# A change to a kernel

A Trainium2 kernel in Tile. Each change is traced through the code before it is run; then its result is given, and at the end why.

## The inputs

From the reference program:

~~~python
D_MODEL = 1024
BATCH = 1
SEQ = 1024
DEPTH = 1
D_S5 = 512
S5_GROUP = 16
S5_GROUPS = D_S5 // S5_GROUP
S5_STATE = 64
D_HY = 512
HY_ORDER = 2
HY_SHORT = 3
HY_BANDS = 16
HY_EMB = 1 + 2 * HY_BANDS
HY_HIDDEN = 64
HY_FAST_DECAY = math.log(1e-2) / 0.3
HY_SLOW_DECAY = math.log(1e-2) / 1.5
N_DIRS = 2
N_BRANCH = 2
D_FF = -(-8 * D_MODEL // (3 * 256)) * 256
D_IN = D_S5 + (HY_ORDER + 1) * D_HY + N_BRANCH * D_MODEL
EPS = 1e-6
kernel_name = "hybrid_s5_hyena_gated_encoder_block"
~~~

The reference program's inputs, by name, type and shape:

~~~text
x: float32 [1, 1024, 1024]
c: float32 [1, 1024]
ada_w: float32 [1, 1024, 6144]
ada_b: float32 [1, 6144]
norm1_g: float32 [1, 1024]
norm2_g: float32 [1, 1024]
w_in: float32 [1, 1024, 4096]
s5_lam_re: float32 [1, 2, 32, 64]
s5_lam_im: float32 [1, 2, 32, 64]
s5_log_step: float32 [1, 2, 32]
s5_b_re: float32 [1, 2, 32, 64, 16]
s5_b_im: float32 [1, 2, 32, 64, 16]
s5_c_re: float32 [1, 2, 32, 16, 64]
s5_c_im: float32 [1, 2, 32, 16, 64]
s5_d: float32 [1, 512]
s5_glu_w: float32 [1, 512, 512]
s5_glu_b: float32 [1, 512]
hy_conv_w: float32 [1, 3, 1536]
hy_conv_b: float32 [1, 1536]
hy_ffn_w1: float32 [1, 33, 64]
hy_ffn_b1: float32 [1, 64]
hy_ffn_w2: float32 [1, 64, 64]
hy_ffn_b2: float32 [1, 64]
hy_ffn_w3: float32 [1, 64, 2048]
hy_ffn_b3: float32 [1, 2048]
hy_freq: float32 [1, 64]
hy_decay: float32 [1, 2048]
hy_bias: float32 [1, 2, 512]
w_branch_a: float32 [1, 512, 1024]
w_branch_b: float32 [1, 512, 1024]
w_out: float32 [1, 1024, 1024]
ffn_w_gu: float32 [1, 1024, 5632]
ffn_w_down: float32 [1, 2816, 1024]
final_g: float32 [1024]
~~~

## The kernel

This version passes the check below. Parts that the changes do not touch are left out, as marked.

~~~python
from contextlib import ExitStack
import numpy as np
import concourse.bass as bass
import concourse.tile as tile
from concourse import mybir
F32 = mybir.dt.float32
F32R = mybir.dt.float32r
I32 = mybir.dt.int32
ACTF = mybir.ActivationFunctionType
ALU = mybir.AluOpType
PSUM = bass.MemoryType.PSUM
DRAM = bass.MemoryType.DRAM
L = 1024
P = 128
MAGIC = 12582912.0
TWO_PI = 6.283185307179586
# ... lines 17 to 19 left out
def _round12(a):
    a32 = np.asarray(a, np.float32)
    b = a32.view(np.uint32).astype(np.uint64)
    lsb = (b >> 12) & 1
    b = ((b + 0x7FF + lsb) >> 12) << 12
    return b.astype(np.uint32).view(np.float32)
def _split_const(a):
    hi = _round12(a)
    return hi, _round12(np.asarray(a, np.float64) - hi.astype(np.float64))
def _slot_times():
    j = np.arange(P)
# ... lines 31 to 35 left out
def make_constants():
# ... lines 37 to 42 left out
    t = np.arange(P)[:, None]
    q = np.arange(P)[None, :]
# ... lines 45 to 49 left out
    k = np.arange(256)
    delta = pi * (2 * n + 1) / 2048
    phi = pi * (2 * n[:, None] + 1) / 512
    rot = np.stack([np.cos(phi * k), np.sin(phi * np.where(k == 0, 256, k))]) * np.cos(delta)[:, None]
    tiles = lambda a: a.reshape(2, 2, P, 256).transpose(2, 0, 1, 3).reshape(P, -1)
    dft = np.concatenate([tiles(rot), dct4(256), d2, a1, s2, s4, d2.T, s2.T, tiles(rot.transpose(0, 2, 1))], axis=1)
    hi, lo = _split_const(dft[:, :A5T_OFF])
    m = [2 * k[:P], (2 * k[:P] - 1) % 512, 2 * k[P:], 2 * k[P:] - 1]
    k = [2 * i + 1 for i in m]
    s = [(-1.0) ** i for i in m]
    m = np.concatenate(ts[:2])
    k += [2 * (2 * m[i * P:(i + 1) * P] + 1) for i in range(2)]
    s += [(-1.0) ** m[i * P:(i + 1) * P] for i in range(2)]
    k += [4 * (2 * np.arange(P) + 1), 8 * np.arange(P)]
    s += [np.ones(P), np.ones(P)]
    ph = pi * np.array(k) / 2048
    s = np.array(s)
    c1 = np.cos(ph) / 1024
    s1 = s * np.sin(ph) / 1024
    c2 = c1.copy()
    c1[7, 0] = 1.0 / 2048
    c2[7, 0] = 0.0
    c1b, s1b = c1[7].copy(), s1[7].copy()
    c1b[0], s1b[0] = 0.0, 1.0 / 2048
    tab = np.zeros((P, 64))
    tab[:, 0:8] = c1.T
    tab[:, 8:16] = s1.T
    tab[:, 16:24] = -c2.T
    tab[:, 24], tab[:, 25] = c1b, s1b
    t01 = np.arange(L + 1, dtype=np.float32) / np.float32(1023)
    for i in range(8):
        tab[:, 26 + i] = -t01[ts[i]]
        tab[:, 34 + i] = -t01[ts[i] + 1]
    tab[:, T_ROUND:T_ROUND + 2] = -1.0
    tab[65, T_ROUND] = tab[1, T_ROUND + 1] = 0.0
    tab[:, T_TAN:T_TAN + 2] = np.tan(delta).reshape(2, P).T
    tab[:, T_NTAN:T_NTAN + 2] = -tab[:, T_TAN:T_TAN + 2]
    tab[1:, T_E] = 1.0
    slot = np.concatenate(ts)
    bands = np.linspace(1e-4, 15, 16, dtype=np.float32)
    feats = np.zeros((33, 2 * L), np.float32)
    for s_ in range(2):
        tt = (slot + s_).astype(np.float32)
        ang = (np.float32(2.0 * np.pi) * tt[:, None] * bands[None, :] / np.float32(L)).astype(np.float32)
        feats[0, s_ * L:(s_ + 1) * L] = tt / np.float32(1023)
        feats[1:17, s_ * L:(s_ + 1) * L] = np.cos(ang).T
        feats[17:33, s_ * L:(s_ + 1) * L] = np.sin(ang).T
    return {
        "c_ident": np.eye(P, dtype=np.float32),
        "c_dft": dft.astype(np.float32),
        "c_dft_hi": hi.astype(np.float32),
# ... lines 101 to 107 stand in the diff
def bc(ap):
    return ap.bitcast(F32)
def split(E, src, hi, lo, lo_eng=None):
    E.nc.scalar.copy(hi, src)
    (lo_eng or E.nc.vector).tensor_tensor(out=lo, in0=src, in1=bc(hi), op=ALU.subtract)
def mm3(E, out, lhs, rhs, start, stop, shared=False):
    n = len(lhs)
    for i in range(n):
        (lh, ll), (rh, rl) = lhs[i], rhs[i]
        first, last = start and i == 0, stop and i == n - 1
        E.nc.tensor.matmul(out=out, lhsT=lh, rhs=rh, start=first, stop=False, skip_group_check=shared)
        E.nc.tensor.matmul(out=out, lhsT=lh, rhs=rl, start=False, stop=False, skip_group_check=shared)
        E.nc.tensor.matmul(out=out, lhsT=ll, rhs=rh, start=False, stop=last, skip_group_check=shared)
def rooms(pool, suffix=""):
    at = pool if callable(pool) else lambda tag: pool
    return lambda tag, shape, name=None, dt=F32, bufs=1: \
        at(tag + suffix).tile(shape, dt, tag=tag + suffix, name=name or tag, bufs=bufs)
def col(ap, i):
    return ap[:, i:i + 1]
def sin_reduced(E, pool, out, a, n):
    nc = E.nc
    k = E.cv.tile([P, n], F32, tag="hk", name="sin_k", bufs=2)
    nc.vector.tensor_scalar(out=k, in0=a, scalar1=1.0 / TWO_PI, scalar2=MAGIC, op0=ALU.mult, op1=ALU.add)
    nc.vector.tensor_scalar(out=k, in0=k, scalar1=MAGIC, scalar2=None, op0=ALU.subtract)
    for c in (C_HI, C_MID, C_LO):
        nc.vector.scalar_tensor_tensor(out=a, in0=k, scalar=-c, in1=a, op0=ALU.mult, op1=ALU.add)
    nc.scalar.activation(out=out, in_=a, func=ACTF.Sin)
def emit_mlp(E, fp, ps):
    nc = E.nc
    feat, w1, w2 = E.mlp_in
    fb = fp.tile([P, 2], F32, name="fb")
    freq = col(E.pf, PF_FR)
    nc.vector.tensor_scalar(out=fb, in0=E.pf[:, PF_FB:PF_FB + 2], scalar1=freq, scalar2=None, op0=ALU.mult)
    for t in range(2):
        c = slice(512 * t, 512 * t + 512)
        h = None
        for layer in range(2):
            a = fp.tile([P, 512], F32, tag="sin_a", name="sin_a", bufs=2)
            pt = ps.tile([P, 512], F32, tag="hps", name="hps", bufs=2)
            if layer == 0:
                for s in range(2):
                    nc.tensor.matmul(out=pt[64 * s:64 * s + 64], lhsT=w1,
                                     rhs=feat[:, s * L + 512 * t:s * L + 512 * t + 512], start=True, stop=True)
            else:
# ... lines 152 to 155 left out
        for s in range(2):
            r, z = slice(64 * s, 64 * s + 64), slice(64 - 64 * s, 128 - 64 * s)
            for out in (E.hid, E.hid1):
                nc.scalar.copy(out[r, s, c], h[r])
            nc.vector.tensor_tensor(out=E.hid[z, s, c], in0=h[r], in1=bc(E.hid[r, s, c]), op=ALU.subtract)
            nc.scalar.copy(E.hid1[z, s, c], E.ones[z, 0:1].to_broadcast([64, 512]))
def emit_filters(E):
    nc, d = E.nc, E.d
    sp = lambda: ps.tile([P, 2, 256], F32, tag="sp", name="sp", bufs=3)
    with ExitStack() as ctx:
        fp = ctx.enter_context(E.tc.tile_pool(name="flt", bufs=1, reuse_waits="tile"))
        ps = ctx.enter_context(E.tc.tile_pool(name="flt_ps", bufs=2, space=PSUM, reuse_waits="tile"))
        for o in range(2):
            for hf in range(2):
# ... lines 170 to 175 left out
                for s in range(2):
# ... lines 177 to 180 left out
                    nc.sync.dma_start(out=w3[z.start:z.start + 2, s], in_=d["hy_ffn_b3"][:, c].to_broadcast([2, 256]))
# ... lines 182 to 184 left out
                nc.sync.dma_start(out=dec, in_=src.to_broadcast([P, 2, 256]))
# ... lines 186 to 189 left out
                nc.scalar.copy(w3h, wd)
                nc.scalar.copy(w3r, w3)
# ... lines 192 to 194 left out
                nc.scalar.activation(out=dec, in_=dec, func=ACTF.Abs)
                ET = fp.tile([P, 8, 256], F32, tag="E", name="ET")
                OT = fp.tile([P, 8, 256], F32, tag="O", name="OT")
                for i in range(8):
# ... lines 199 to 204 left out
                    for s in range(2):
                        nc.scalar.activation(out=ex[:, s], in_=dec[:, s], func=ACTF.Exp,
                                             scale=col(E.tab, 26 + 8 * s + i))
# ... lines 208 to 216 left out
                for ft in (7, 6, 4, 5, 0, 1, 2, 3):
                    if ft >= 4:
                        pt = spectrum(E, sp, ft, parts)
                    elif ft % 2 == 0:
                        both = fp.tile([P, 2, 2, 256], F32, tag="ze", name="both")
                        spectrum_odd(E, sp, ft // 2, parts, [both[:, 0], both[:, 1]])
# ... lines 223 to 227 left out
                    for j in range(nk):
                        nc.scalar.activation(out=kt[:, j], in_=pt[:, 0], func=ACTF.Copy,
                                             scale=col(E.tab, combos[j][0]))
# ... lines 231 to 234 left out
def fold(E, room, Tc, Ts):
    nc = E.nc
    V, GP = nc.vector, nc.gpsimd
    one = Ts is Tc
# ... lines 239 to 243 left out
    def put(s, i, src, eng):
        if one:
            parts[s].append((src,))
        else:
            split(E, src, *parts[s][i], eng)
    def butterflies(T):
        ze = room("ze", [P, 4, 256])
        V.tensor_tensor(out=ze, in0=T[:, 0:4], in1=T[:, 7:3:-1], op=ALU.add)
        zo = T[:, 0:4]
        V.tensor_tensor(out=zo, in0=zo, in1=T[:, 7:3:-1], op=ALU.subtract)
        return ze, zo
    def even_c(ze, w):
        q = room("fq", [P, 2, 256])
        V.tensor_tensor(out=q, in0=ze[:, 0:2], in1=ze[:, 3:1:-1], op=ALU.add)
        V.tensor_tensor(out=w[:, 0:2], in0=ze[:, 0:2], in1=ze[:, 3:1:-1], op=ALU.subtract)
        GP.tensor_tensor(out=w[:, 2], in0=q[:, 0], in1=q[:, 1], op=ALU.subtract)
        GP.tensor_tensor(out=w[:, 3], in0=q[:, 0], in1=q[:, 1], op=ALU.add)
        put("even", 0, w, GP)
    def even_s(zo, w):
        q = room("fq", [P, 2, 256])
        V.tensor_tensor(out=q, in0=zo[:, 0:2], in1=zo[:, 3:1:-1], op=ALU.subtract)
        V.tensor_tensor(out=w[:, 1::-1], in0=zo[:, 0:2], in1=zo[:, 3:1:-1], op=ALU.add)
        GP.tensor_tensor(out=w[:, 2], in0=q[:, 0], in1=q[:, 1], op=ALU.add)
        GP.tensor_tensor(out=w[:, 3], in0=q[:, 0], in1=q[:, 1], op=ALU.subtract)
        put("even", 1, w, GP)
    def odd(i, z, w):
        if one:
# ... lines 271 to 273 left out
            GP.tensor_tensor(out=w[:, 0:2], in0=w[:, 0:2], in1=z[:, 0:2], op=ALU.add)
            GP.tensor_tensor(out=w[:, 2:4], in0=w[:, 2:4], in1=z[:, 3:1:-1], op=ALU.add)
# ... lines 276 to 297 left out
def transform(E, out, offs, rhs, start, stop, shared=False):
# ... lines 299 to 304 left out
        E.nc.tensor.matmul(out=out, lhsT=c32(E, offs[i]), rhs=rhs[i][0], start=start and i == 0,
                           stop=stop and i == n - 1, skip_group_check=shared)
def spectrum(E, sp, ft, parts):
    out = sp()
# ... lines 309 to 316 left out
def butterfly(E, out, a, b, special, eng):
# ... lines 318 to 322 left out
    else:
        for o, op in zip(out, (ALU.add, ALU.subtract)):
            eng.tensor_tensor(out=o, in0=a, in1=b, op=op)
def spectrum_odd(E, sp, k, parts, out):
    for m in range(2):
        pt = sp()
# ... lines 329 to 331 left out
        if m == 0:
            E.nc.scalar.copy(out[1], pt)
        else:
            butterfly(E, out, out[1], pt, k == 0, E.nc.vector)
def combine_even(E, room, inv, product):
# ... lines 337 to 341 left out
        bank = inv("EA")
# ... lines 343 to 347 left out
    nc.scalar.copy(m4, banks[1])
    m3 = room("t2", [P, 2, 256], "m3", bufs=2)
    nc.scalar.copy(m3, banks[0])
    G = [room("g", [P, 2, 256], "G", bufs=4) for _ in range(2)]
    nc.gpsimd.tensor_tensor(out=G[0], in0=m3, in1=m4, op=ALU.add)
    TT(out=G[1], in0=m3, in1=m4, op=ALU.subtract)
# ... lines 354 to 356 left out
        for bank, i in ((EC, 0), (ES, 1)):
# ... lines 358 to 362 left out
    for n in range(2):
        TT(out=ce[:, n], in0=EC[:, n], in1=G[n][:, 0], op=ALU.add)
        TT(out=ce[:, 3 - n], in0=G[n][:, 0], in1=EC[:, n], op=ALU.subtract)
        TT(out=so[:, 2 * n], in0=ES[:, 1 - n], in1=G[n][:, 1], op=ALU.add)
        TT(out=so[:, 3 - 2 * n], in0=ES[:, 1 - n], in1=G[n][:, 1], op=ALU.subtract)
    return ce, so
def combine_odd(E, room, inv, g, ce, so, y):
    V = E.nc.vector
    for i, z in enumerate((so, ce[:, 3::-1])):
        U, W = inv("U"), inv("W")
        for m, bank in enumerate((U, W)):
# ... lines 374 to 376 left out
        for out, own, other, t in ((z[:, 0:2], U, W, T_NTAN), (z[:, 3:1:-1], W, U, T_TAN)):
# ... lines 378 to 383 left out
    V.tensor_tensor(out=y[:, 0:4], in0=ce, in1=so, op=ALU.add)
    E.nc.gpsimd.tensor_tensor(out=y[:, 7:3:-1], in0=ce, in1=so, op=ALU.subtract)
def times_filter(E, room, X, o, hf, ft):
# ... lines 387 to 390 left out
    nc.vector.tensor_tensor(out=t2, in0=X[:, ::-1], in1=kt[:, 1:2].to_broadcast([P, 2, 256]), op=ALU.mult)
# ... lines 392 to 396 left out
    else:
        nc.vector.tensor_tensor(out=X, in0=X, in1=kt[:, 0:1].to_broadcast([P, 2, 256]), op=ALU.mult)
# ... lines 399 to 402 left out
def long_conv(E, room, inv, sp, T, o, hf, out):
    parts = fold(E, room, T, T)
    yield
    def even(ft):
        X = room("t1", [P, 2, 256], "X", bufs=2)
        E.nc.scalar.copy(X, spectrum(E, sp, ft, parts))
# ... lines 409 to 411 left out
    for k in range(2):
        X = [room("t1", [P, 2, 256], "X", bufs=2) for _ in range(2)]
        spectrum_odd(E, sp, k, parts, X)
# ... lines 415 to 422 left out
def hyena_half(E, room, ps, hf):
    nc = E.nc
    slots = lambda name: room("T", [P, 8, 256], name)
    inv = lambda name: ps.tile([P, 2, 256], F32, tag=f"inv{hf}", name=name, bufs=2)
    sp = lambda name="sp": ps.tile([P, 2, 256], F32, tag=f"sp{hf}", name=name)
    T, x1 = slots("T"), room("x", [P, 8, 256], "x1")
    nc.sync.dma_start(out=T, in_=E.vT[hf])
    nc.sync.dma_start(out=x1, in_=E.x1T[hf])
    y = yield from long_conv(E, room, inv, sp, T, 0, hf, lambda: slots("y"))
# ... lines 432 to 437 left out
    y = yield from long_conv(E, room, inv, sp, y, 1, hf, lambda: slots("yy"))
    for th in range(2):
        for c in range(2):
            pt = (inv if c or th else sp)("yT").rearrange("p a (b q) -> p (a b) q", q=P)
# ... lines 442 to 449 left out
def side_by_side(*gens):
    out, left = {}, dict(enumerate(gens))
# ... lines 452 to 460 left out
def emit_hyena(E, fill):
    nc, d = E.nc, E.d
    with ExitStack() as ctx:
        hp = [ctx.enter_context(E.tc.tile_pool(name=f"hy{i}", bufs=1, reuse_waits="tile")) for i in range(3)]
        where = {t: i for i, tags in enumerate(HY_ROOMS) for t in tags}
        room = [rooms(lambda tag: hp[where.get(tag, 2)], str(hf)) for hf in range(2)]
        ps = ctx.enter_context(E.tc.tile_pool(name="hy_ps", bufs=1, space=PSUM, reuse_waits="tile"))
        E.c32 = E.dft.tile([P, A5T_OFF], F32, tag="hi", name="c32")
        E.c32t = E.dft.tile([P, NCONST - A5T_OFF], F32, tag="lo", name="c32t")
# ... lines 470 to 472 left out
        at = E.tc.cur_priority
# ... lines 474 to 487 left out
def cmul(E, pool, out, a, b, shape, tag, eng=None, conj=False):
    eng = eng or E.nc.vector
    for k, op in enumerate((ALU.add, ALU.subtract) if conj else (ALU.subtract, ALU.add)):
        t = [pool.tile(shape, F32, tag=f"{tag}{i}", name=f"{tag}{i}") for i in range(2)]
        pairs = ((a[0], b[0]), (a[1], b[1])) if k == 0 else ((a[1], b[0]), (a[0], b[1]))
        for i in range(2):
            eng.tensor_tensor(out=t[i], in0=pairs[i][0], in1=pairs[i][1], op=ALU.mult)
        eng.tensor_tensor(out=out[k], in0=t[0], in1=t[1], op=op)
def s5_params(E, op, sp, ps):
    nc, d = E.nc, E.d
    V = nc.vector
    G = 32
    n = [0]
    scr = sp.tile([P, 56, G], F32, name="s5scr")
# ... lines 502 to 506 left out
        V.tensor_scalar(out=out, in0=a, scalar1=s1, scalar2=s2, op0=op0, op1=op1 or ALU.bypass)
# ... lines 508 to 510 left out
        V.tensor_tensor(out=out, in0=a, in1=b, op=op)
# ... lines 512 to 514 left out
        V.scalar_tensor_tensor(out=out, in0=a, scalar=s, in1=b, op0=op0, op1=op1)
# ... lines 516 to 522 left out
    def exp_parts(x):
# ... lines 524 to 531 left out
        tt(q, r, ALU.add, out=q)
        ts(k, 127.0, 8388608.0, ALU.add, ALU.mult, out=k)
        ki = sp.tile([P, G], I32, tag="ki", name="ki")
# ... lines 535 to 538 left out
    def load_t(name):
        raw = sp.tile([G, P], F32, tag="raw", name="raw", bufs=2)
        for s in range(2):
            nc.sync.dma_start(out=raw[:, 64 * s:64 * s + 64], in_=d[name][0, s])
        pt = ps.tile([P, G], F32, tag="tt", name="ptr", bufs=2)
        nc.tensor.transpose(pt, raw, E.ident[0:G, 0:G])
        o = new()
        nc.scalar.copy(o, pt)
# ... lines 547 to 549 left out
    for s in range(2):
        nc.sync.dma_start(out=ls[64 * s:64 * s + 64], in_=d["s5_log_step"][0, s:s + 1].to_broadcast([64, G]))
    sc, e = exp_parts(ls)
    step = tt(sc, e)
    tt(step, sc, ALU.add, out=step)
# ... lines 555 to 558 left out
    tt(em1, sc, ALU.add, out=em1)
# ... lines 560 to 568 left out
    stt(s, 1.0, h, ALU.add, ALU.mult, out=s)
# ... lines 570 to 576 left out
    num = tt(em1, m2, ALU.subtract)
    den = tt(lre, lre)
    t = tt(lim, lim)
    tt(den, t, ALU.add, out=den)
    V.reciprocal(den, den)
    cre, cim = new(), new()
    tt(num, lre, out=cre)
    tt(aim, lim, out=t)
    tt(cre, t, ALU.add, out=cre)
    tt(cre, den, out=cre)
    tt(aim, lre, out=cim)
    tt(num, lim, out=t)
    tt(cim, t, ALU.subtract, out=cim)
    tt(cim, den, out=cim)
    r8 = tt(mag, mag)
    tt(r8, r8, out=r8)
    tt(r8, r8, out=r8)
    w = ts(th, 1.0 / TWO_PI, 1536.0, ALU.mult, ALU.add)
    ts(w, 1536.0, op0=ALU.subtract, out=w)
    for c in (C_HI, C_MID, C_LO):
        stt(w, -c, th, out=th)
    wl = ts(th, 1.0 / TWO_PI)
    u8 = (ts(tt(s, s), -2.0, 1.0, ALU.mult, ALU.add), stt(s, 2.0, cc, ALU.mult, ALU.mult))
    for _ in range(3):
        sq = (new(), new())
        cmul(E, sp, sq, u8, u8, [P, G], "u8t")
        u8 = sq
    pw = [sp.tile([P, 9, G], F32, name=f"pw{i}") for i in range(2)]
    V.memset(pw[0][:, 0], 1.0)
    V.memset(pw[1][:, 0], 0.0)
    for i, a in enumerate((are, aim)):
        V.tensor_copy(pw[i][:, 1], a)
    for m in (1, 2, 4):
        b = [pw[i][:, m:m + 1].to_broadcast([P, m, G]) for i in range(2)]
        cmul(E, sp, [pw[i][:, m + 1:2 * m + 1] for i in range(2)], [pw[i][:, 1:m + 1] for i in range(2)], b,
             [P, m, G], f"pwt{m}_")
    ec = [op.tile([P, 9, G], F32, name=f"ec{i}") for i in range(2)]
    eb = [op.tile([P, 8, G], F32, name=f"eb{i}") for i in range(2)]
    f, b = slice(0, 64), slice(64, 128)
    ebt = [sp.tile([P, 8, G], F32, name=f"ebt{i}") for i in range(2)]
    for i in range(2):
        nc.scalar.copy(ec[i][f], pw[i][f])
        nc.scalar.copy(ec[i][b, 0], pw[i][b, 0])
        nc.scalar.copy(ec[i][b, 1:9], pw[i][b, 8:0:-1])
# ... lines 621 to 630 stand in the diff
    f, b = slice(0, 64), slice(64, 128)
    with ExitStack() as ctx:
        op = ctx.enter_context(E.tc.tile_pool(name="s5k", bufs=1, reuse_waits="tile"))
        ps = ctx.enter_context(E.tc.tile_pool(name="s5_ps", bufs=1, space=PSUM, reuse_waits="tile"))
        cs = op.tile([P, 8], F32, name="cs2")
        nc.scalar.activation(out=cs, in_=E.pf[:, PF_C:PF_C + 8], func=ACTF.Silu)
        nc.vector.tensor_copy(E.cs, cs)
# ... lines 638 to 644 stand in the diff
        V.memset(halfpi, float(np.pi / 2))
        dcol = op.tile([64, 8], F32, name="dcol")
        nc.sync.dma_start(out=dcol, in_=d["s5_d"][0].rearrange("(q r) -> r q", r=64))
        diag = op.tile([64, 16], F32, name="diag")
        V.tensor_copy(diag, E.ident[0:64, 0:16])
        for g in range(1, 4):
            V.tensor_tensor(out=diag, in0=diag, in1=E.ident[0:64, 16 * g:16 * g + 16], op=ALU.add)
        bz = [op.tile([P, 640], F32, name=f"bz{k}") for k in range(2)]
        W = P + 2
        xs = [op.tile([P, 4, W], F32, name=f"xs{k}") for k in range(2)]
        rd = op.tile([P, 4, W], F32, name="rd")
        for t in bz + xs + [rd]:
            GP.memset(t, 0.0)
        T = lambda tag, shape=None, bufs=1: sp.tile(shape or [P, 4, P], F32, tag=tag, name=tag, bufs=bufs)
# ... lines 659 to 671 stand in the diff
            pt = ps.tile([P, 2, 64], F32, tag="tt", name="tc", bufs=2)
            for i in range(2):
                nc.tensor.transpose(pt[:, i], craw[i], E.ident[0:64, 0:64])
            ct = T("ct", [P, 2, 64])
            nct = T("nct", [P, 2, 64])
            nc.scalar.copy(ct, pt)
            nc.scalar.mul(nct, pt, -1.0)
            cv = lambda ap, i: ap[:, i].rearrange("p (g c) -> p g c", g=4)
            CC = [T(f"cc{i}", [P, 4, 9, 16], 2) for i in range(2)]
            sh = [P, 4, 9, 16]
            for k, (c_, sgn) in enumerate(((ct, ALU.subtract), (nct, ALU.add))):
                tmp = [T(f"rt{i}", sh) for i in range(2)]
# ... lines 684 to 691 stand in the diff
            for i in range(2):
                pt = ps.tile([P, 4, P], F32, tag="tt", name="tt", bufs=2)
                for g in range(4):
                    nc.tensor.transpose(pt[:, g], Bw[i][:, g].rearrange("p t c -> p (t c)"), E.ident)
                bt = T(f"BT{i}")
                nc.scalar.copy(bt, pt)
                BT.append(bt)
            for k in range(2):
                for s in range(2):
                    r = slice(64 * s, 64 * s + 64)
                    o = bz[k][r, 64 * s:64 * s + 576].rearrange("p (q x) -> p q x", x=144)[:, :, 0:16]
                    nc.scalar.copy(o, Bb[k][r])
            kp = ps.tile([P, 9, 16], F32, tag="tt", name="kp", bufs=2)
            for g in range(4):
                for k in range(2):
                    nc.tensor.matmul(out=kp, lhsT=bz[k][:, P * g:P * g + P], rhs=CC[k][:, g],
                                     start=(g == 0 and k == 0), stop=(g == 3 and k == 1))
            Kt = T("Kt", [P, 9, 16])
            kb = T("kb", [64, 16])
            nc.scalar.copy(Kt, kp)
            nc.scalar.copy(kb, kp[b, 0])
            V.scalar_tensor_tensor(out=kb, in0=diag, scalar=dcol[:, q:q + 1], in1=kb, op0=ALU.mult, op1=ALU.add)
            V.tensor_tensor(out=Kt[f, 0], in0=kp[f, 0], in1=kb, op=ALU.add)
            line = E.klines[gs].rearrange("g c x -> (g c) x")
            nc.sync.dma_start(out=line[:, 112:240], in_=Kt[f, 0:8].rearrange("p i c -> p (i c)"))
            nc.sync.dma_start(out=line[:, 0:112], in_=Kt[b, 2:9].rearrange("p i c -> p (i c)"))
            D = T("D", bufs=2)
            for t in range(8):
                nc.sync.dma_start(out=D[16 * t:16 * t + 16],
                                  in_=E.klines[gs, :, 16 * (7 - t):16 * (7 - t) + P].rearrange("g c x -> c g x"))
            U = T("U", bufs=2)
            nc.sync.dma_start(out=U, in_=E.uS[gs].rearrange("g t c j -> (t c) g j"))
            J = lambda ap: ap[:, gs].unsqueeze(2).to_broadcast([P, 4, P])
            ph, kk, co, si = T("ph"), T("phk"), T("cos"), T("sin")
            for g in range(4):
                nc.scalar.activation(out=ph[:, g], in_=j8[:, 0], func=ACTF.Copy, scale=col(wh, 4 * q + g))
            V.tensor_scalar(out=kk, in0=ph, scalar1=MAGIC, scalar2=None, op0=ALU.add)
            V.scalar_tensor_tensor(out=ph, in0=kk, scalar=MAGIC, in1=ph, op0=ALU.subtract, op1=ALU.subtract)
            for g in range(4):
                V.scalar_tensor_tensor(out=ph[:, g], in0=j8[:, 0], scalar=col(wl, 4 * q + g), in1=ph[:, g],
                                       op0=ALU.mult, op1=ALU.subtract)
            nc.scalar.activation(out=kk, in_=ph, func=ACTF.Abs)
# ... lines 734 to 747 stand in the diff
                V.tensor_tensor(out=p[0], in0=bu[i], in1=co, op=ALU.mult)
                V.tensor_tensor(out=p[1], in0=bu[1 - i], in1=si, op=ALU.mult)
                V.tensor_tensor(out=xs[i][:, :, 1:P + 1], in0=p[0], in1=p[1], op=sgn)
            S = [T(f"S{i}", [P, 4, W]) for i in range(2)]
            fl = lambda ap: ap.rearrange("p g j -> p (g j)")
# ... lines 753 to 761 stand in the diff
                p = [beside[:, 2 * (q % 2) + k] if i else T(f"rt{k}") for k in range(2)]
                eng.tensor_tensor(out=p[0], in0=S[0][:, :, 1:P + 1], in1=(co, si)[i], op=ALU.mult)
                eng.tensor_tensor(out=p[1], in0=S[1][:, :, 1:P + 1], in1=(si, co)[i], op=ALU.mult)
                eng.tensor_tensor(out=M[i], in0=p[0], in1=p[1], op=sgn)
# ... lines 766 to 773 stand in the diff
            nc.sync.dma_start(out=E.zS[q // 2][4 * (q % 2):4 * (q % 2) + 4].rearrange("g t c j -> (t c) g j"), in_=z)
def emit_consts(E, cp):
    nc, d = E.nc, E.d
    E.ident = cp.tile([P, P], F32, name="ident")
    nc.sync.dma_start(out=E.ident, in_=d["c_ident"])
    E.ones = cp.tile([P, P], F32, name="ones")
    nc.vector.memset(E.ones, 1.0)
def emit_dft(E, cp):
    nc, d = E.nc, E.d
    E.tab = cp.tile([P, 64], F32, name="tab")
    nc.sync.dma_start(out=E.tab, in_=d["c_tab"])
    E.dft_hi, E.dft_lo = (E.dft.tile([P, A5T_OFF], F32R, tag=n, name="dft_" + n) for n in ("hi", "lo"))
    nc.gpsimd.dma_start(out=E.dft_hi, in_=d["c_dft_hi"])
    nc.gpsimd.dma_start(out=E.dft_lo, in_=d["c_dft_lo"])
PK_ADA, PK_N1, PK_N2, PK_GB, PK_CW, PK_CB = 0, 48, 56, 64, 68, 104
PF_C, PF_FB, PF_FR = 0, 8, 10
def load_setup(E, fp):
    nc, d = E.nc, E.d
    first = fp.tile([11, P], F32, name="first")
    rows = E.wp.tile([P, P], F32, tag="wf", name="rows", bufs=2)
    nc.vector.memset(rows, 0.0)
    nc.sync.dma_start(out=first[PF_C:PF_C + 8], in_=d["c"].rearrange("a (r p) -> (a r) p", p=P))
    for off, name in ((PF_FB, "hy_ffn_b1"), (PF_FB + 1, "hy_ffn_b2"), (PF_FR, "hy_freq")):
        nc.sync.dma_start(out=first[off:off + 1].rearrange("a (s c) -> a s c", s=2),
                          in_=d[name].unsqueeze(1).to_broadcast([1, 2, 64]))
    for off, n, name in ((PK_ADA, 48, "ada_b"), (PK_N1, 8, "norm1_g"), (PK_N2, 8, "norm2_g"), (PK_GB, 4, "s5_glu_b"),
                         (PK_CB, 12, "hy_conv_b")):
        nc.gpsimd.dma_start(out=rows[off:off + n], in_=d[name].rearrange("a (r p) -> (a r) p", p=P))
    nc.gpsimd.dma_start(out=rows[PK_CW:PK_CW + 36], in_=d["hy_conv_w"][0].rearrange("k (r p) -> (k r) p", p=P))
    feat = fp.tile([33, 2 * L], F32, name="feat")
    w1 = fp.tile([33, 64], F32, name="w1")
    w2 = fp.tile([P, P], F32, name="w2")
    nc.sync.dma_start(out=w1, in_=d["hy_ffn_w1"][0])
    nc.sync.dma_start(out=feat, in_=d["c_feat"])
    nc.vector.memset(w2, 0.0)
    for s in range(2):
        r = slice(64 * s, 64 * s + 64)
        nc.sync.dma_start(out=w2[r, r], in_=d["hy_ffn_w2"][0])
    E.rows, E.mlp_in = (first, rows), (feat, w1, w2)
def emit_setup(E, cp):
    nc = E.nc
    E.pf, E.pk = (cp.tile([P, n], F32, name=f"pk{n}") for n in (11, P))
    for rows, out in zip(E.rows, (E.pf, E.pk)):
        n = rows.shape[0]
        pt = E.mm.tile([P, n], F32, tag="mm", name="pkp")
        nc.tensor.transpose(pt, rows, E.ident[0:n, 0:n])
        nc.vector.tensor_copy(out, pt)
    E.cs = cp.tile([P, 8], F32, name="cs")
    nc.scalar.activation(out=E.cs, in_=E.pf[:, PF_C:PF_C + 8], func=ACTF.Silu)
    E.mod = cp.tile([P, 4, 8], F32, name="mod")
# ... lines 824 to 849 left out
def emit_ada_end(E, psum, chunks, room):
    nc = E.nc
    for n, q in enumerate(chunks):
# ... lines 853 to 862 left out
def mod_columns(E, q, acc, psum, out, gain=None):
    nc = E.nc
    pt = psum.tile([P, 8], F32, tag="mm", name="modp")
# ... lines 866 to 870 left out
def sum_sq(E, x, junk, out):
    E.nc.scalar.activation(out=junk, in_=x, func=ACTF.Square, accum_out=out)
def inv_rms(E, ss, n=1):
    nc = E.nc
    V = nc.vector
    v, r, w = (ss[:, i * n:i * n + n] for i in range(3))
    V.tensor_scalar(out=v, in0=v, scalar1=1.0 / L, scalar2=1e-6, op0=ALU.mult, op1=ALU.add)
    nc.scalar.activation(out=r, in_=v, func=ACTF.Sqrt)
    V.reciprocal(r, r)
    V.scalar_tensor_tensor(out=w, in0=r, scalar=-0.5, in1=r, op0=ALU.mult, op1=ALU.mult)
    V.tensor_tensor(out=w, in0=w, in1=v, op=ALU.mult)
    V.scalar_tensor_tensor(out=r, in0=w, scalar=1.5, in1=r, op0=ALU.add, op1=ALU.mult)
    return r
def normalised_T(E, psum, tag, xs, dg, k):
    pt = psum.tile([P, 4, P], F32, tag=tag, name="xT")
    for i in range(4):
        E.nc.tensor.matmul(out=pt[:, i], lhsT=xs[i][:, P * k:P * k + P], rhs=dg[:, i], start=True, stop=True)
# ... lines 888 to 891 left out
        E.nc.vector.tensor_scalar(out=dg[:, i], in0=E.ident, scalar1=col(r, i), scalar2=None, op0=ALU.mult)
    return dg
def load_w(E, ap, kt=8, cols=P, tile=None):
# ... lines 895 to 897 left out
    h, l = (tile(i, [P, kt, cols]) if tile else E.wp.tile([P, kt, cols], F32R, tag=t, name=t, bufs=2)
            for i, t in enumerate(("wh", "wl")))
# ... lines 900 to 904 left out
def load_ada1(E, ap, n):
# ... lines 906 to 908 left out
        E.nc.sync.dma_start(out=w, in_=src)
# ... lines 910 to 915 left out
    for i, t in enumerate(w):
        E.nc.sync.dma_start(out=t, in_=src[:, m * i:m * i + m])
    return lambda k: w[k // m][:, k % m]
def emit_mod1(E, ap, ps, blocks):
    nc = E.nc
    V = nc.vector
    acc = ap.tile([P, L], F32, name="shacc")
    row = ap.tile([1, L], F32, name="scrow")
    for n, c in enumerate(ADA1):
# ... lines 925 to 937 left out
        else:
# ... lines 939 to 941 left out
            nc.scalar.copy(row[:, r], pt)
    pt = ps.tile([P, 16], F32, tag="mcol", name="mcol")
# ... lines 944 to 947 left out
    V.tensor_tensor(out=E.mod[:, 0:2].rearrange("p a b -> p (a b)"), in0=pt, in1=E.pk[:, PK_ADA:PK_ADA + 16], op=ALU.add)
    V.scalar_tensor_tensor(out=E.mod[:, 1], in0=E.mod[:, 1], scalar=1.0, in1=E.pk[:, PK_N1:PK_N1 + 8],
                           op0=ALU.add, op1=ALU.mult)
# ... lines 951 to 958 left out
        E.nc.sync.dma_start(out=x, in_=E.d["x"][0, P * t:P * t + P])
# ... lines 960 to 965 left out
def emit_norm1(E):
    nc = E.nc
    for th in range(2):
        xs = E.x8[4 * th:4 * th + 4]
        dg = diagonals(E, E.wp, "wl", E.r1[th])
        for k in range(8):
            pt = normalised_T(E, E.mm, "mm", xs, dg, k)
            h = E.cv.tile([P, 512], F32, tag="hk", name="hk", bufs=2)
            scale, shift = col(E.mod[:, 1], k), col(E.mod[:, 0], k)
            if k % 2:
                nc.scalar.activation(out=h, in_=pt, func=ACTF.Identity, scale=scale, bias=shift)
            else:
                nc.vector.tensor_scalar(out=h, in0=pt, scalar1=scale, scalar2=shift, op0=ALU.mult, op1=ALU.add)
# ... lines 979 to 986 left out
def proj(E, c, halves=(0, 1)):
    w = load_w(E, E.d["w_in"][0, :, P * c:P * c + P])
    for th in halves:
        pt = E.mm.tile([P, 512], F32, tag="mm", name="pj")
# ... lines 991 to 993 left out
def emit_conv(E, ct):
    nc = E.nc
    V = nc.vector
# ... lines 997 to 999 left out
    for r, pt in proj(E, 4 + ct):
        nc.scalar.copy(u[:, r], pt)
        nc.scalar.activation(out=a[:, r], in_=pt, func=ACTF.Identity, scale=w[1], bias=col(E.pk, PK_CB + ct))
    pt = u
    M, A = ALU.mult, ALU.add
    V.scalar_tensor_tensor(out=a[:, 1:L], in0=pt[:, 0:L - 1], scalar=w[0], in1=a[:, 1:L], op0=M, op1=A)
    if ct >= 8:
        V.scalar_tensor_tensor(out=a[:, 0:L - 1], in0=pt[:, 1:L], scalar=w[2], in1=a[:, 0:L - 1], op0=M, op1=A)
# ... lines 1008 to 1011 left out
    V.scalar_tensor_tensor(out=s[:, :, 0], in0=u4[:, :, 1:P + 1], scalar=w[2], in1=a4[:, :, 0:P], op0=M, op1=A)
    V.scalar_tensor_tensor(out=s[:, :, 1, P - 1:0:-1], in0=u4[:, :, P + 1:256], scalar=w[2], in1=a4[:, :, P:255],
                           op0=M, op1=A)
    V.scalar_tensor_tensor(out=s[:, 0:3, 1, 0], in0=u4[:, 1:4, 0], scalar=w[2], in1=a4[:, 0:3, 255], op0=M, op1=A)
    V.tensor_copy(s[:, 3, 1, 0:1], a[:, L - 1:L])
    E.turn.append((ct, s))
def emit_turn(E):
    nc = E.nc
    for ct, s in E.turn:
        dst = (E.vT if ct < 4 else E.x1T)[(ct % 4) // 2]
        o = P * (ct % 2)
        for g in (0, 4):
# ... lines 1024 to 1027 left out
            nc.scalar.copy(tt, tp)
            nc.sync.dma_start(out=dst[:, g:g + 4, o:o + P], in_=tt)
    E.turn = []
def emit_u(E, ct):
    u = E.cv.tile([P, 8, P], F32, tag="cv", name="us", bufs=3)
    for r, pt in proj(E, ct):
        E.nc.scalar.copy(u[:, :, r.start // 8:r.stop // 8], pt.rearrange("p (j t) -> p t j", t=8))
    for g in range(8):
        E.nc.sync.dma_start(out=E.uS[8 * ct + g].rearrange("t c j -> c t j"), in_=u[16 * g:16 * g + 16])
GATES_A = 12
def emit_gates_a(E):
    for c in range(16):
# ... lines 1040 to 1042 left out
        for r, pt in proj(E, 16 + c, halves):
            E.nc.scalar.activation(out=g[:, r], in_=pt, func=ACTF.Tanh, scale=0.5)
        E.nc.sync.dma_start(out=E.gates[c, :, r0], in_=g[:, r0])
def emit_gates_b(E, psum):
    nc = E.nc
    for c in range(GATES_A, 16):
        w = load_w(E, E.d["w_in"][0, :, 2048 + P * c:2048 + P * c + P])
        pt = psum.tile([P, 512], F32, tag="mm", name="gp")
        dense(E, pt, w, lambda k: E.hT[k, 0], 8)
        g = E.gp.tile([P, 512], F32, tag="g", name="g", bufs=4)
        nc.scalar.activation(out=g, in_=pt, func=ACTF.Tanh, scale=0.5)
        nc.sync.dma_start(out=E.gates[c, :, 0:512], in_=g)
def emit_glu(E):
    nc, d = E.nc, E.d
    V = nc.vector
    hb = E.cp.tile([P, 4], F32, name="hb")
    V.tensor_scalar(out=hb, in0=E.pk[:, PK_GB:PK_GB + 4], scalar1=0.5, scalar2=None, op0=ALU.mult)
    nat = lambda ap: ap.rearrange("p (j t) -> p t j", t=8)
    with E.tc.tile_pool(name="glu", bufs=1, reuse_waits="tile") as zp:
        zf = []
        zh, zl = ([zp.tile([P, L], F32R, name=f"z{n}{i}") for i in range(4)] for n in "hl")
        for i in range(4):
# ... lines 1065 to 1067 left out
            nc.scalar.activation(out=f, in_=f, func=ACTF.Gelu_apprx_tanh)
            nc.scalar.copy(nat(zh[i]), f)
            V.tensor_tensor(out=nat(zl[i]), in0=f, in1=nat(bc(zh[i])), op=ALU.subtract)
            zf.append(f)
        for c in range(4):
            w = load_w(E, d["s5_glu_w"][0, :, P * c:P * c + P], 4)
            sg = E.cv.tile([P, L], F32, tag="cv", name="sg", bufs=3)
            for th in range(2):
# ... lines 1076 to 1078 left out
                nc.scalar.activation(out=sg[:, r], in_=pt, func=ACTF.Tanh, bias=col(hb, c), scale=0.5)
# ... lines 1080 to 1087 left out
    return E.h0.tile([P, 512], F32R, tag=t, name="z" + t)
# ... lines 1089 to 1114 left out
    V = nc.vector
# ... lines 1116 to 1118 left out
    with E.tc.tile_pool(name="brb", bufs=1, reuse_waits="tile") as zp:
# ... lines 1120 to 1135 left out
def norm2_rows(E, pool, ps, tag, sq):
    nc = E.nc
    ss = E.cp.tile([P, 12], F32, name="ss2")
    nc.vector.tensor_reduce(out=ss[:, 0:4], in_=sq, op=ALU.add, axis=mybir.AxisListType.X)
# ... lines 1140 to 1143 left out
    pt = ps.tile([P, 512], F32, tag=tag, name="rrow")
    nc.tensor.matmul(out=pt, lhsT=E.ones, rhs=dg.rearrange("p a b -> p (a b)"), start=True, stop=True)
    row = pool("rrow", [P, 512])
    nc.scalar.copy(row, pt)
    return row
def norm2(E, out, xs, k, row, ps, tag):
    nc = E.nc
    pt = ps.tile([P, 4, P], F32, tag=tag, name="xT2")
    for i in range(4):
        nc.tensor.transpose(pt[:, i], xs[i][:, P * k:P * k + P], E.ident)
    pt = pt.rearrange("p a b -> p (a b)")
    scale, shift = (col(E.mod[:, i], k) for i in (3, 2))
    if k % 2:
        nc.scalar.activation(out=out, in_=pt, func=ACTF.Identity, scale=scale)
        nc.gpsimd.tensor_tensor(out=out, in0=out, in1=row, op=ALU.mult)
    else:
        nc.vector.scalar_tensor_tensor(out=out, in0=pt, scalar=scale, in1=row, op0=ALU.mult, op1=ALU.mult)
    nc.scalar.activation(out=out, in_=out, func=ACTF.Identity, bias=shift)
def emit_out(E, psum, x1, even, between):
    nc, d = E.nc, E.d
    V = nc.vector
    with E.tc.tile_pool(name="wo", bufs=1, reuse_waits="tile") as op, \
            E.tc.tile_pool(name="n2", bufs=3, space=PSUM, reuse_waits="tile") as ps:
        for th in range(2):
            xs = x1[4 * th:4 * th + 4]
            sq = E.cp.tile([P, 4, 4], F32, name="sq")
            for q in range(4):
                cs = slice(256 * q, 256 * q + 256)
                wh, wl = ((op if q % 2 else even).tile([P, 8, 256], F32R, tag=t, name=t) for t in ("woh", "wol"))
                for k in range(0, 8, 4):
# ... lines 1174 to 1176 left out
                    split(E, f, wh[:, k:k + 4], wl[:, k:k + 4])
                for i in range(4):
                    pt = psum.tile([P, 256], F32, tag="mm", name="wop")
                    r = slice(P * i, P * i + P)
                    mm3(E, pt, [(E.mT[k, th][0][:, r], E.mT[k, th][1][:, r]) for k in range(8)],
                        [(wh[:, k], wl[:, k]) for k in range(8)], True, True)
# ... lines 1183 to 1210 left out
def emit_norm2_end(E, fp, ps, x1, sq, close, more, step):
    nc = E.nc
    V = nc.vector
# ... lines 1214 to 1216 left out
    V.tensor_reduce(out=ss[:, 0:4], in_=sq, op=ALU.add, axis=mybir.AxisListType.X)
# ... lines 1218 to 1220 left out
        V.tensor_scalar(out=dg[:, i], in0=E.ident, scalar1=col(r, i), scalar2=None, op0=ALU.mult)
# ... lines 1222 to 1228 left out
    for k in range(8):
        pt = normalised_T(E, ps, "b", x1[4:8], dg, k)
        h = room("h2", [P, 512])
        nc.scalar.activation(out=h, in_=pt, func=ACTF.Identity, scale=col(E.mod[:, 3], k), bias=col(E.mod[:, 2], k))
# ... lines 1233 to 1240 left out
    at = [(lambda: pool.tile([P, 512], F32R, tag="a", name="h2T")) if i < 2 else mine for i in range(4)]
# ... lines 1242 to 1257 left out
def emit_gu(E, fp, ps, begin):
    nc, d = E.nc, E.d
    V = nc.vector
    u = lambda name: fp.tile([P, 512], F32, tag="u", name=name, bufs=NU)
    bank = lambda: ps.tile([P, 512], F32, tag="b", name="gu")
    def weights(f, A):
# ... lines 1264 to 1267 left out
        gh, gl = (E.wp.tile([P, 8, P], F32R, tag=t, name=t, bufs=2) for t in ("wh", "wl"))
# ... lines 1269 to 1282 left out
        V.tensor_tensor(out=s1, in0=u1, in1=u2, op=ALU.add)
# ... lines 1284 to 1298 left out
    def gate(A):
# ... lines 1300 to 1304 left out
        nc.scalar.copy(p1, X)
# ... lines 1306 to 1308 left out
        nc.scalar.activation(out=s, in_=X, func=ACTF.Silu)
# ... lines 1310 to 1312 left out
        nc.scalar.copy(p5, Z)
# ... lines 1314 to 1318 left out
        V.tensor_tensor(out=g2, in0=Y, in1=p1, op=ALU.add)
        V.tensor_tensor(out=g2, in0=Z, in1=g2, op=ALU.add)
        nc.scalar.activation(out=g2, in_=g2, func=ACTF.Silu)
# ... lines 1322 to 1324 left out
        V.tensor_tensor(out=a2, in0=Y, in1=p1, op=ALU.add)
        V.tensor_tensor(out=a2, in0=a2, in1=p5, op=ALU.add)
        V.tensor_tensor(out=a2, in0=a2, in1=g2, op=ALU.mult)
# ... lines 1328 to 1330 left out
        V.tensor_tensor(out=a1, in0=Y, in1=p1, op=ALU.add)
        V.tensor_tensor(out=a1, in0=a1, in1=s, op=ALU.mult)
        E.act += [a1, a2]
        yield
    def each(gs, n=1):
        for _ in range(n):
            for g in gs:
                next(g)
    for j in range(FH):
        E.act = []
        A = [{}, {}]
        prep = [weights(f, a) for f, a in zip((j, j + FH), A)]
        two = [gate(a) for a in A]
# ... lines 1344 to 1357 left out
        S = [u("S") for _ in range(4)]
        strassen_a(V.tensor_tensor, a11, a12, a21, a22, *S)
        for n, t in zip(("A11", "A12", "A22", "S1", "S2", "S3", "S4"), [a11, a12, a22] + S):
            nc.sync.dma_start(out=E.ad[n][j], in_=t)
def load_a(E, t, n, j):
    E.nc.sync.dma_start(out=t, in_=E.ad[n][j])
def load_b(E, t, i, h, j):
    r = (FH * (i - 1) + j) * P
    E.nc.sync.dma_start(out=t, in_=E.d["ffn_w_down"][0, r:r + P, 512 * (h - 1):512 * h])
def down_step(E, out, a, b, start, stop, tiles=range(4)):
# ... lines 1368 to 1373 left out
def emit_down_begin(E, fp, ps):
    X = banks(ps)
    for j in range(EARLY):
        ops = []
        for n in range(2):
# ... lines 1379 to 1383 left out
            t = E.wp.tile([P, 2, 512], F32R, tag=("wh", "wl")[n], name="dop", bufs=2) if j < 2 else \
# ... lines 1385 to 1389 left out
def emit_down(E, fp, ps, X):
    nc, d = E.nc, E.d
    V, GP = nc.vector, nc.gpsimd
# ... lines 1393 to 1397 left out
    def operand(src, eng):
        t = fp.tile([P, 2, 512], F32R, tag="op", name="dop", bufs=25)
        split(E, src, t[:, 0], t[:, 1], eng)
# ... lines 1401 to 1410 left out
    def b(n, j):
# ... lines 1412 to 1427 left out
        return operand(t, GP if j % 3 == 2 else V)
    def product(out, na, nb, start, j0=0, groups=(range(4),)):
        ops = []
        for tiles in groups:
# ... lines 1432 to 1440 left out
    def add(t, h, c, own=None):
# ... lines 1442 to 1444 left out
    def done(t, h):
        sum_sq(E, y[t, h], v("junk"), sq[:, t, h:h + 1])
        GP.tensor_tensor(out=y[t, h], in0=y[t, h], in1=half(fg, h), op=ALU.mult)
# ... lines 1448 to 1455 left out
    for t in product(X, "A11", "B11", True, EARLY):
        p1.append(v("p1"))
        nc.scalar.copy(p1[t], X[t])
    Y = banks(ps)
    g2, fg = (fp.tile([P, L], F32, name=n) for n in ("g2r", "fg"))
    nc.sync.dma_start(out=g2, in_=E.g2d.to_broadcast([P, L]))
    nc.sync.dma_start(out=fg, in_=d["final_g"].rearrange("(a c) -> a c", a=1).to_broadcast([P, L]))
# ... lines 1463 to 1475 left out
    for t in product(X, "S1", "T1", True):
        p5.append(v("p5"))
        nc.scalar.copy(p5[t], X[t])
# ... lines 1479 to 1493 left out
    E = Env()
    E.tc, E.nc, E.d = tc, tc.nc, d
# ... lines 1496 to 1500 left out
        E.kspec = D("kspec", [2, 2, 8, P, 3, 256])
        E.vT, E.x1T = D("vT", [2, P, 8, 256]), D("x1T", [2, P, 8, 256])
        E.x2, E.za = D("x2", [4, P, L]), D("za", [4, P, 2, L])
        E.klines, E.uS = D("klines", [32, 16, 240]), D("uS", [32, 8, 16, P])
# ... lines 1505 to 1594 left out
_OUTS = [((1, 1024, 1024), "float32")]
def kernel(**inputs):
# ... lines 1597 to 1603 left out
    for name, a in [(n, inputs[n]) for n in _INS] + list(make_constants().items()):
        a = _np.ascontiguousarray(a)
        arrays[f"in_{name}_dram"] = a
        args[name] = nc.dram_tensor(f"in_{name}_dram", a.shape, _mybir.dt.from_np(a.dtype), kind="ExternalInput").ap()
    for i, (shape, dtype) in enumerate(_OUTS):
        dt = _mybir.dt.from_np(_np.dtype(dtype))
# ... lines 1610 to 1615 left out
~~~

## The check

Each version is built for the chip and then run in the instruction-level simulator with its race detector on. The run must end, and the outputs must be finite and agree with the reference within bounds. A version can fail by a data race, a semaphore race, a deadlock, NaN or inf, wrong values, a read of memory that it has not written, or a refusal by the build. The simulator fills memory that was never written with NaN and refuses most reads of bytes that still belong to an earlier tile. Tile gives a tile its slot at its first write; tiles of one tag take their slots in the order in which the code first writes them, while other ready work may be reordered; a deadlock over slots is found when the kernel is built. The race detector takes semaphore waits and drains, with what follows from them, as order. Queue order serves between TensorE's matmuls and transposes, except in the row-tile case below; on another engine it does not order a compute instruction's write after an earlier compute instruction's read, whatever the distance. It also counts as data races, when nothing orders them, two engines on one PSUM bank and 32-partition quadrant, reads included; two matmuls from different row tiles of one tiling mode into one bank and quadrant; and two Pool instructions in which different Q7 cores both read or both write the same 16 partitions, the cores being counted from each operand's start partition. A wait on an engine's compute instruction covers its earlier compute instructions. Most reads of SBUF or PSUM bytes last written under another tensor's name are refused, padding included.

## Change 1, to the kernel above

~~~diff
--- before.py
+++ after.py
@@ -101,7 +101,7 @@
         "c_dft_lo": lo.astype(np.float32),
         "c_tab": tab.astype(np.float32),
         "c_feat": feats,
-        "c_j8": np.repeat(np.stack([8.0 * np.arange(P), 8.0 * np.arange(P)[::-1]]).astype(np.float32), 64, axis=0),
+        "c_j8": np.repeat(8.0 * np.arange(P, dtype=np.float32)[None], P, axis=0),
     }
 class Env:
     pass
@@ -621,10 +621,16 @@
         nc.scalar.copy(ebt[i][f], pw[i][f, 7::-1])
         nc.scalar.copy(ebt[i][b], pw[i][b, 0:8])
     cmul(E, sp, eb, ebt, [x.unsqueeze(1).to_broadcast([P, 8, G]) for x in u8], [P, 8, G], "ebm", conj=True)
-    keep = op.tile([P, 5, G], F32, name="s5keep")
-    for i, a in enumerate((cre, cim, r8, w, wl)):
+    Bb = [op.tile([P, G, 16], F32, name=f"bb{i}") for i in range(2)]
+    raw = [sp.tile([P, G, 16], F32, name=f"braw{i}") for i in range(2)]
+    for x, n in zip(raw, ("re", "im")):
+        for s in range(2):
+            nc.sync.dma_start(out=x[64 * s:64 * s + 64], in_=d["s5_b_" + n][0, s].rearrange("g p c -> p g c"))
+    cmul(E, sp, Bb, raw, [x.unsqueeze(2).to_broadcast([P, G, 16]) for x in (cre, cim)], [P, G, 16], "bt")
+    keep = op.tile([P, 3, G], F32, name="s5keep")
+    for i, a in enumerate((r8, w, wl)):
         nc.gpsimd.tensor_copy(keep[:, i], a)
-    return (keep[:, 0], keep[:, 1]), keep[:, 2], keep[:, 3], keep[:, 4], ec, eb
+    return Bb, keep[:, 0], keep[:, 1], keep[:, 2], ec, eb
 def emit_s5(E, before):
     nc, d = E.nc, E.d
     V, GP = nc.vector, nc.gpsimd
@@ -638,7 +644,7 @@
         j8 = op.tile([P, 1, P], F32, name="j8")
         nc.sync.dma_start(out=j8[:, 0], in_=d["c_j8"])
         with E.tc.tile_pool(name="s5p", bufs=1, reuse_waits="tile") as pp:
-            coef, r8, wh, wl, ec, eb = s5_params(E, op, pp, ps)
+            bball, r8, wh, wl, ec, eb = s5_params(E, op, pp, ps)
             before()
         sp = ctx.enter_context(E.tc.tile_pool(name="s5", bufs=1, reuse_waits="tile"))
         halfpi = op.tile([P, 1], F32, name="halfpi")
@@ -659,13 +665,10 @@
         beside = E.dft.tile([P, 4, 4, P], F32, tag="ax", name="beside")
         for q in range(8):
             gs = slice(4 * q, 4 * q + 4)
-            B4 = lambda ap, n: ap[:, gs].unsqueeze(2).to_broadcast([P, 4, n])
-            braw = [T(f"braw{i}", [P, 4, 16], 2) for i in range(2)]
-            craw = [T(f"craw{i}", [64, P], 2) for i in range(2)]
+            craw = [T(f"craw{i}", [64, P]) for i in range(2)]
             for s in range(2):
                 r = slice(64 * s, 64 * s + 64)
                 for i, n in enumerate(("re", "im")):
-                    nc.sync.dma_start(out=braw[i][r], in_=d["s5_b_" + n][0, s, gs].rearrange("g p c -> p g c"))
                     nc.sync.dma_start(out=craw[i][:, r], in_=d["s5_c_" + n][0, s, gs].rearrange("g c p -> (g c) p"))
             e4 = lambda ap, n, m: ap[:, :, gs].rearrange("p t g -> p g t").unsqueeze(3).to_broadcast([P, 4, n, m])
             b4 = lambda ap, n, m: ap.unsqueeze(2).to_broadcast([P, 4, n, m])
@@ -684,8 +687,7 @@
                 for i in range(2):
                     V.tensor_tensor(out=tmp[i], in0=b4(cv(c_, i), 9, 16), in1=e4(ec[i ^ k], 9, 16), op=ALU.mult)
                 V.tensor_tensor(out=CC[k], in0=tmp[0], in1=tmp[1], op=sgn)
-            Bb = [T(f"bb{i}", [P, 4, 16], 2) for i in range(2)]
-            cmul(E, sp, Bb, braw, [B4(coef[0], 16), B4(coef[1], 16)], [P, 4, 16], "bt", GP)
+            Bb = [x[:, gs] for x in bball]
             Bw = [T(f"bw{i}", [P, 4, 8, 16]) for i in range(2)]
             cmul(E, sp, Bw, [b4(x, 8, 16) for x in Bb], [e4(x, 8, 16) for x in eb], [P, 4, 8, 16], "wt", GP)
             BT = []
@@ -734,14 +736,15 @@
             nc.scalar.activation(out=ph, in_=ph, func=ACTF.Sin, scale=float(np.pi))
             nc.scalar.activation(out=kk, in_=kk, func=ACTF.Sin, scale=-float(np.pi), bias=halfpi)
             nc.scalar.activation(out=co, in_=ph, func=ACTF.Square)
-            V.tensor_scalar(out=co, in0=co, scalar1=-2.0, scalar2=1.0, op0=ALU.mult, op1=ALU.add)
+            nc.scalar.activation(out=co, in_=co, func=ACTF.Identity, scale=-2.0, bias=1.0)
             V.scalar_tensor_tensor(out=si, in0=ph, scalar=2.0, in1=kk, op0=ALU.mult, op1=ALU.mult)
             nc.scalar.copy(rd[:, :, 1:P + 1], J(r8))
             bu = []
             for i in range(2):
                 pt = ps.tile([P, 4, P], F32, tag=f"bu{i}", name=f"bu{i}")
                 for g in range(4):
-                    nc.tensor.matmul(out=pt[:, g], lhsT=BT[i][:, g], rhs=U[:, g], start=True, stop=True)
+                    for r, x in ((f, U[:, g]), (b, U[:, g, ::-1])):
+                        nc.tensor.matmul(out=pt[r, g], lhsT=BT[i][:, g, r], rhs=x, start=True, stop=True)
                 bu.append(pt)
             for i, sgn in ((0, ALU.add), (1, ALU.subtract)):
                 p = [T(f"rt{k}") for k in range(2)]
@@ -753,9 +756,7 @@
             n = 4 * W
             for i in range(2):
                 o, r, x = fl(S[i]), fl(rd), fl(xs[i])
-                V.tensor_tensor_scan(out=o[f, 1:n], data0=r[f, 0:n - 1], data1=x[f, 0:n - 1], initial=0.0,
-                                     op0=ALU.mult, op1=ALU.add)
-                V.tensor_tensor_scan(out=o[b, n - 2::-1], data0=r[b, n - 1:0:-1], data1=x[b, n - 1:0:-1], initial=0.0,
+                V.tensor_tensor_scan(out=o[:, 1:n], data0=r[:, 0:n - 1], data1=x[:, 0:n - 1], initial=0.0,
                                      op0=ALU.mult, op1=ALU.add)
             M = [T(f"M{i}") for i in range(2)]
             for i, sgn, eng in ((0, ALU.subtract, V), (1, ALU.add, GP)):
@@ -766,8 +767,9 @@
             yp = ps.tile([P, 4, P], F32, tag="yp", name="yp")
             for g in range(4):
                 for k in range(2):
-                    nc.tensor.matmul(out=yp[:, g], lhsT=CC[k][:, g, 1:9].rearrange("p i c -> p (i c)"), rhs=M[k][:, g],
-                                     start=k == 0, stop=False)
+                    w = CC[k][:, g, 1:9].rearrange("p i c -> p (i c)")
+                    nc.tensor.matmul(out=yp[:, g], lhsT=w[f], rhs=M[k][f, g], start=k == 0, stop=False)
+                    nc.tensor.matmul(out=yp[:, g], lhsT=w[b], rhs=M[k][b, g, ::-1], start=False, stop=False)
                 nc.tensor.matmul(out=yp[:, g], lhsT=D[:, g], rhs=U[:, g], start=False, stop=True)
             z = T("z")
             nc.scalar.copy(z, yp)
~~~

### Trace

1. The hunks, in order.
- `c_j8`: every row becomes 0, 8, ..., 1016; rows 64-127 are no longer reversed. Shape stays [128,128].
- `s5_params`: new `bb0/1` in `op` and `braw0/1` in `sp` (pool `s5p`), [128,32,16] fp32; four DMAs; a `cmul` with tags `bt0/1`; `s5keep` shrinks to 3 rows.
- The caller takes `bball` in place of `coef`.
- Loop head: per-q `braw` is removed; `craw0/1` go from 2 buffers to 1.
- `Bb` becomes the view `x[:, gs]`; the GpSimd `cmul` is removed.
- `co` affine moves from VectorE to ScalarE; each `bu{i}` matmul splits into two, by output partitions `f` and `b`.
- Two half scans become one scan over 128 partitions into `S0/1`.
- Each `yp` matmul over `CC`/`M` splits into two, by input partitions `f` and `b`.

2. Hoisted `Bb`. `raw` gets partitions 0-63 for s=0 and 64-127 for s=1, all 32 groups, so every byte of `braw0/1` is written before `cmul` reads it. `cmul` writes `t[0]`, `t[1]`, then `out[k]` whole, for k=0 and 1. All operands are SBUF fp32 starting at partition 0, on VectorE. `cre`, `cim` are read while `s5p` is open. `Bb` is allocated by `op.tile`, so it outlives `s5p`. For q=0, 3, 7 the view covers groups 0-3, 12-15, 28-31, shape [128,4,16] as before. `keep[:, 0..2]` map to `r8, w, wl`, matching the caller's `r8, wh, wl`.

3. Space. Each new tile is 32·16·4 = 2048 B per partition: 4096 B in `s5k`, 8192 B in `s5p` (`braw` and `bt`). `s5keep` drops 256 B. Pool `s5` loses 1024 (`braw`), 1024 (`bb`), 512 (`bt`) and 1024 (`craw`), 3584 B in all. During the loop the net is +256 B; during `s5p` it is about +12 KiB. The other pools live then are left out, so the total cannot be formed. PSUM tags are unchanged.

4. Can `craw` with one buffer deadlock? For each q the DMAs write `craw[i]`, then `nc.tensor.transpose(pt[:, i], craw[i], ...)` is the only printed reader. The slot for q+1 frees once the transposes of q finish, and those need only a `tt` slot that earlier work of q-1 releases. The chain runs forward in q, so no cycle forms. The removed GpSimd `cmul` took with it only the waits on `braw` and `keep`; the `wt` `cmul` now waits on VectorE's `bb` writes as tile dataflow.

5. `co` on ScalarE. `Square` writes `co`, then `Identity` reads and writes it in place with scale -2 and bias 1: 1 - 2·sin², the former value. The read-after-write on one tile is a tracked dependency. `Identity` is one of the functions with a 1 ULP budget, so the value is not degraded. The float `bias=1.0` is an immediate, which the Trainium skill's "ScalarE: Activation LUTs" says the instruction can carry; how the builder lowers it is not printed.

6. Split `bu` matmuls. For g=0: `out=pt[f, 0]` with `lhsT=BT[i][:, 0, f]` (K=128, M=64), then `out=pt[b, 0]` with `BT[i][:, 0, b]` and `U[:, 0, ::-1]`. Both read SBUF partitions 0-127, hence the same row tile. They write quadrants 0-1 and 2-3 of one bank, as different column tiles. Each has `start=True, stop=True`, so nothing accumulates and cleared bits cost no data. After g=3 all 4·128 columns on all partitions are written. The reversed moving operand steps -1 element in the free dimension only, within the row of `U`. These writes do not conflict.

7. Values of the backward half. Column j' of `bu[b]` now holds chunk 127-j'. The old phase for chunk j was 8·(127-j), which equals 8·j' in the new order, as the new `c_j8` gives. The scan writes `o[:, 1:520]` with W=130, n=520: position p takes inputs up to p-1. Columns 0 and 129 of `rd` and `xs` keep their memset zeros, so the state resets between groups. `M` reads `S[:, :, 1:129]`, flat positions 1-128, 131-258, 261-388, 391-518, all inside 1..519; the unwritten position 0 is not read. The state at j' covers chunks above 127-j', as the old reverse scan did, and `M[k][b, g, ::-1]` restores chunk order. The arithmetic is consistent.

8. Split `yp` matmuls. `yp` is [128,4,128] fp32, 2048 B, exactly one bank. For q=0, g=0 the order is:
- k=0: `lhsT=w[f]`, `rhs=M[0][f, 0]`, K=64 from partition 0, start; then `lhsT=w[b]`, `rhs=M[0][b, 0, ::-1]`, K=64 from partition 64.
- k=1: the same pair, f then b, no start.
- `D[:, 0]`, K=128, stop.

`w` has 8·16 = 128 columns, so every one writes `yp[:, 0]` on partitions 0-127, all four quadrants. The written-bit logic alone is sound: the first matmul clears the bank's bits and overwrites, the rest add, and g=1..3 clear only bits of finished groups.

9. Are the f and b matmuls ordered? The row tile position follows the operands' start partition: row 0 for f, row 64 for b, both 64 rows by 128 columns, one tiling mode. The Trainium skill's "TensorE: Matmul & The Clock Gate" states that matmuls in distinct row groups run concurrently, starting a few nanoseconds apart; start and end in program order do not keep their writes from overlapping. The Trainium skill's "PSUM — Partial Sum Buffer" states that different row tiles may not access one bank at once, that software must synchronise them, and that such writes raise a collision. Tile gives two TensorE instructions queue order only, which the check does not accept across row tiles. Between `w[f]` and `w[b]` stands no wait or drain: both read the same tiles `CC[k]` and `M[k]`, so any wait for those inputs is already met at the f matmul and neither waits on the other's completion. The pair writes the same columns, bank and quadrants unordered. It occurs first at q=0, g=0, k=0 and repeats for every k, g and q up to 7.

10. The remaining readers. `nc.scalar.copy(z, yp)` follows the last matmul of the tile as a cross-engine dependency, and the store of `z` is unchanged.

11. Weighing. Steps 2, 4, 6 and 7 close. Two doubts at build time stay open without evidence in the printed lines: the 12 KiB growth while `s5p` is open, and the lowering of the float bias or the reversed operand. Either would come earlier if real. The conflict of step 9 is likely present on every schedule, since the two matmuls follow each other in the code with only queue order and no wait or drain between them. The expected result is a data race on the `yp` bank at the first `w[b]` matmul.

Verdict before the run: it fails with a data race (chance of passing: 10 in 100).

### Result

The version failed with a data race.

~~~text
PsumBankConflict: PSUM bank conflict (core 0): PE WRITE(yp_2987) and the earlier PE WRITE(yp_2987) both use PSUM bank 7, partitions 0-31, and nothing orders them: the earlier instruction is PE instruction #1373 and engine PE is only synchronized with PE instructions through #1340. PSUM collision: two Tensor Engine matmuls from different row tiles (stationary operands at SBUF partitions 0 and 64, tiling mode 64x128) write the same PSUM bank quadrant (partitions 0-127 and 0-127) without ordering. The PE array runs different row tiles of one tiling mode concurrently; on trn2 this is NRT error 1004 (PSUM_COLLISION) at 4 or more fp32 columns per matmul and silently wrong sums at 1-2 columns.
Prior Instruction I-2988 :  PE Matmult wait:S[DVE_49]>=609 out=[dt.float32@yp_2987_set:[[512, 128], [1, 128]]] in=[dt.float32@M0_2977_set:[[512, 64], [1, 128]], dt.float32@cc0_2854_set+16:[[576, 64], [1, 128]]] start_tensor_calc=True stop_tensor_calc=False tile_size=(64, 128) tile_position=(0, 0) 
Current Instruction I-2989 :  PE Matmult out=[dt.float32@yp_2987_set:[[512, 128], [1, 128]]] in=[dt.float32@M0_2977_set+32895:[[512, 64], [-1, 128]], dt.float32@cc0_2854_set+36880:[[576, 64], [1, 128]]] start_tensor_calc=False stop_tensor_calc=False tile_size=(64, 128) tile_position=(64, 0) 
~~~

## Trying a fix

Step 9 found this: I-2988 and I-2989 are the `w[f]` and `w[b]` matmuls of k=0, row tiles 0 and 64, both writing `yp` in bank 7. A repair needs one row tile, so `M` must hold its backward half in chunk order before TensorE reads it.

~~~diff
--- before.py
+++ after.py
@@ -764,11 +764,11 @@
                 eng.tensor_tensor(out=p[0], in0=S[0][:, :, 1:P + 1], in1=(co, si)[i], op=ALU.mult)
                 eng.tensor_tensor(out=p[1], in0=S[1][:, :, 1:P + 1], in1=(si, co)[i], op=ALU.mult)
-                eng.tensor_tensor(out=M[i], in0=p[0], in1=p[1], op=sgn)
+                V.tensor_tensor(out=M[i][f], in0=p[0][f], in1=p[1][f], op=sgn)
+                V.tensor_tensor(out=M[i][b, :, ::-1], in0=p[0][b], in1=p[1][b], op=sgn)
             yp = ps.tile([P, 4, P], F32, tag="yp", name="yp")
             for g in range(4):
                 for k in range(2):
-                    w = CC[k][:, g, 1:9].rearrange("p i c -> p (i c)")
-                    nc.tensor.matmul(out=yp[:, g], lhsT=w[f], rhs=M[k][f, g], start=k == 0, stop=False)
-                    nc.tensor.matmul(out=yp[:, g], lhsT=w[b], rhs=M[k][b, g, ::-1], start=False, stop=False)
+                    nc.tensor.matmul(out=yp[:, g], lhsT=CC[k][:, g, 1:9].rearrange("p i c -> p (i c)"), rhs=M[k][:, g],
+                                     start=k == 0, stop=False)
                 nc.tensor.matmul(out=yp[:, g], lhsT=D[:, g], rhs=U[:, g], start=False, stop=True)
             z = T("z")
~~~

All `yp` matmuls now use 128 input partitions, one row tile. The two half writes cover `M` whole, and reversing the backward output replaces reversing the moving operand. VectorE takes both halves, so no Pool instruction starts at partition 64 and shifts its Q7 cores; its reads of `beside` are tracked dependencies. No tile or space is added. A hidden fault at a later q, or in values, remains the smaller risk. Chance of passing: 88 in 100.

The patched version passed the check.

The run confirms the repair in the simulator; the patched version was not run on a chip. It cures the fault: each `yp` matmul again has one row tile, and the single scan stays. It gives up GpSimd's share of the last step, as the `M[1]` combination moves to VectorE, and splits both combinations in two. "A repair needs one row tile" is too strong: a wait for completion wherever one row tile follows another on `yp` would also do. With such waits `M` need not hold its backward half in chunk order.

## Why change 1 failed

The deciding rule is in the Trainium skill's "PSUM — Partial Sum Buffer": different row tiles may not use one bank at once, and software must synchronise them. Before the change each of these matmuls contracted all 128 partitions, so no such pair existed.

A chip would be harmed too: that page reports error 1004 from 4 fp32 columns per matmul, and these write 128 (chip not run).

The trace in hindsight. Step 9 decided it. Its "first at q=0" is likely; the message confirms only g=0, k=0.

Step 4 is false in "took with it only the waits on `braw` and `keep`": the waits for reuse of the `bb` and `bt` slots went too, without effect on the result.

Step 2 rested on the left-out `new()` for where `cre` and `cim` live; step 3 could not form its total.

The kernel built, which settles the doubts of step 11 on space, `bias=1.0` and reversed operands. The patched version keeps the code of steps 2 to 7, except that the reversal `M[k][b, g, ::-1]` of step 7 moves into the VectorE write of `M[i][b, :, ::-1]` and that `M[1]` is no longer written by GpSimd, so their values hold in the simulator.

To carry over. When a change splits a matmul by the partitions of `lhsT` and `rhs`, check whether the pieces start at different SBUF partitions and write the same PSUM bank and quadrant with only queue order between them. A split by output partitions with full-height operands, as in `pt[r, g]`, stays within one row tile.
